# A change to a kernel

A Trainium2 kernel in Tile. Each change is traced through the code before it is run; then its result is given, and at the end why.

## The inputs

From the reference program:

~~~python
D_MODEL = 2048
BATCH = 1
SEQ = 256
DEPTH = 2
HEAD_DIM = 128
N_RET_HEADS = 6
N_ATT_HEADS = 6
N_GMLP_GROUPS = 4
RET_WIDTH = N_RET_HEADS * HEAD_DIM
ATT_WIDTH = N_ATT_HEADS * HEAD_DIM
GMLP_WIDTH = N_GMLP_GROUPS * HEAD_DIM
MIX_WIDTH = RET_WIDTH + ATT_WIDTH + GMLP_WIDTH
IN_SPLITS = (RET_WIDTH, RET_WIDTH, RET_WIDTH, RET_WIDTH,
             ATT_WIDTH, ATT_WIDTH, ATT_WIDTH,
             GMLP_WIDTH, GMLP_WIDTH)
IN_WIDTH = sum(IN_SPLITS)
RET_CHUNK = 128
ATT_BLOCK = 128
GMLP_CHUNK = 128
DILATED_PATTERNS = ((128, 1), (512, 4), (2048, 16))
D_FF = 5632
CONV_WIDTH = 3
ROPE_BASE = 10000.0
EPS = 1e-6
NEG_INF = -1e30
kernel_name = "hybrid_retention_dilated_gmlp_trunk"
_first_inputs = setup_inputs
_narrow_inputs = setup_inputs
~~~

The reference program's inputs, by name, type and shape:

~~~text
x: float32 [1, 256, 2048]
norm1_w: float32 [2, 2048]
w_in: float32 [2, 2048, 6400]
ret_norm_w: float32 [2, 768]
att_norm_w: float32 [2, 768]
gmlp_ln_w: float32 [2, 512]
gmlp_ws: float32 [2, 4, 128, 128]
gmlp_bs: float32 [2, 4, 128]
gmlp_out_w: float32 [2, 512]
w_out: float32 [2, 2048, 2048]
norm2_w: float32 [2, 2048]
w_up: float32 [2, 2048, 11264]
conv_w: float32 [2, 3, 11264]
conv_b: float32 [2, 11264]
w_down: float32 [2, 5632, 2048]
final_norm_w: float32 [2048]
~~~

## The kernel

This version passes the check below.

~~~python
from collections import deque
import concourse.bass as bass
import concourse.tile as tile
from concourse import mybir
from concourse.masks import make_identity
import concourse._compat as _compat
def _warn_once_fixed(msg, *args, **kwargs):
    kwargs.pop("level", None)
_compat.warn_once_per_call_stack = _warn_once_fixed
_compat.log.warn_once_per_call_stack = _warn_once_fixed
try:
    bass.log.warn_once_per_call_stack = _warn_once_fixed
except Exception:
    pass
F32 = mybir.dt.float32
F32R = mybir.dt.float32r
AF = mybir.ActivationFunctionType
ALU = mybir.AluOpType
AX = mybir.AxisListType
P = 128
D = 2048
S = 256
DEPTH = 2
H = 6
G = 4
DFF = 5632
NK = D // P
INW = 6400
UPW = 2 * DFF
NF = DFF // P
EPS = 1e-6
SCALE = P ** -0.5
RQ, RK, RV, RG, AQ, AK, AV, GU, GV = 0, 768, 1536, 2304, 3072, 3840, 4608, 5376, 5888
PIECE = 1024
PPC = 1
RAW = 5
CHUNK = PIECE * PPC
TOTAL = DEPTH * (D * INW + D * D + D * UPW + DFF * D) // P
NCHUNK = TOTAL // CHUNK
SLACK = 64
PLACES = ((32, 0), (0, 32))
LAYER_PIECES = TOTAL // PIECE // DEPTH
QK_PIECES = 2 * H * D // PIECE
AV_PIECES = H * D // PIECE
REST_PIECES = (2 * H + 2 * G) * D // PIECE
APART = 4
WARM = 7
FFN_PARTS = ((0, 16), (16, 32), (32, 44))
C_N1 = 0
C_N2 = C_N1 + DEPTH * NK
C_MIX = C_N2 + DEPTH * NK
C_FN = C_MIX + DEPTH * NK
C_BS = C_FN + NK
C_CONV = C_BS + DEPTH * G
NPAR = C_CONV + DEPTH * 88 * 4
K_LC = 0
K_RM = K_LC + 384
K_COS = K_RM + H * 256
K_SIN = K_COS + 256
NCST = K_SIN + 256
MIX_ROWS = [768 + i * P for i in range(6)] + [1536 + i * P for i in range(4)] + [i * P for i in range(6)]
Q_ATT, Q_GM, Q_RET = 0, 6, 10
def token_major(p):
    p %= LAYER_PIECES
    a, b = QK_PIECES + AV_PIECES, 2 * QK_PIECES + AV_PIECES
    return QK_PIECES <= p < a or b <= p < b + REST_PIECES
class Weights:
    def __init__(self, nc, stream, raw, hp, lp, ahead, step):
        self.nc, self.stream, self.raw, self.hp, self.lp = nc, stream, raw, hp, lp
        self.ahead, self.step = ahead, step
        self.plan = []
        self.pos = 0
        self.loaded = {}
        self.nload = 0
        self.parts = {}
        self.nsplit = 0
        self.npieces = TOTAL // PIECE
        self.stirred = False
        self.moved = 0
    def place(self, p):
        other = self.stirred and p - self.moved >= APART
        if other:
            self.stirred, self.moved = False, p
        a = PLACES[token_major(p)][other]
        return slice(a, a + PIECE)
    def load(self, upto):
        while self.nload < min(upto, NCHUNK):
            c = self.nload
            t = self.raw.tile([P, CHUNK], F32, name=f"raw{c}", tag="raw")
            self.nc.sync.dma_start(t, self.stream[c])
            self.loaded[c] = t
            self.nload += 1
    def first(self, c, *between):
        t = self.raw.tile([P, CHUNK], F32, name=f"raw{c}", tag="raw")
        for i, load in enumerate(between):
            load()
            sl = slice(i * CHUNK // 2, (i + 1) * CHUNK // 2)
            self.nc.sync.dma_start(t[:, sl], self.stream[c][:, sl])
        self.loaded[c] = t
        self.nload += 1
    def split_hi(self, p, halves=(0, 1)):
        c = p // PPC
        self.load(c + 1)
        src = self.loaded[c][:, (p % PPC) * PIECE : (p % PPC + 1) * PIECE]
        if p not in self.parts:
            at = self.place(p)
            hi = self.hp.tile([P, PIECE + SLACK], F32R, name=f"hi{p}", tag="hi")
            lo = self.lp.tile([P, PIECE + SLACK], F32R, name=f"lo{p}", tag="lo")
            self.parts[p] = (hi[:, at], lo[:, at], src)
        hi = self.parts[p][0]
        for h in self._halves(p, halves):
            self.nc.scalar.activation(hi[:, h], src[:, h], AF.Copy)
    def _halves(self, p, halves):
        if len(halves) == 2 and p:
            return [slice(0, PIECE)]
        return [slice(i * PIECE // 2, (i + 1) * PIECE // 2) for i in halves]
    def split_lo(self, p, halves=(0, 1)):
        hi, lo, src = self.parts[p]
        for h in self._halves(p, halves):
            self.nc.vector.tensor_tensor(lo[:, h], src[:, h], hi[:, h].bitcast(F32), op=ALU.subtract)
        if p % PPC == PPC - 1 and 1 in halves:
            self.loaded.pop(p // PPC)
            if p >= 2:
                self.load(p // PPC + RAW + 1)
    def take(self, mat, l, row, col, width):
        p, off = divmod(self.pos, PIECE)
        if off == 0:
            new = list(range(self.nsplit, min(p + (self.ahead if p >= 8 else 2 if p else 1) + 1, self.npieces)))
            self.nsplit += len(new)
            if p < 8:
                for q in new:
                    self.split_hi(q)
                    self.split_lo(q)
                self.step(0)
                self.step(1)
            else:
                self.step(0)
                self.step(1)
                for q in new:
                    self.split_hi(q)
                    self.split_lo(q)
            self.parts.pop(p - 1, None)
        assert off + width <= PIECE
        self.plan.append((mat, l, row, col, width))
        self.pos += width
        hi, lo, _ = self.parts[p]
        return hi[:, off : off + width], lo[:, off : off + width]
def trunk_kernel(tc, x0, xt, stream, par, cst, wst, lnw, out):
    from contextlib import ExitStack
    nc = tc.nc
    V, A, T, GP = nc.vector, nc.scalar, nc.tensor, nc.gpsimd
    ctx = ExitStack()
    with ctx:
        E = ctx.enter_context
        def pool(name, bufs=1):
            return E(tc.tile_pool(name=name, bufs=bufs))
        cp, xp, pp, qp = pool("cst"), pool("xres"), pool("px"), pool("qx")
        wk, fw = pool("mix"), pool("ffn")
        raw, hp, lp = pool("raw", RAW), pool("hi", 4), pool("lo", 4)
        ps = E(tc.tile_pool(name="ps", bufs=4, space=bass.MemoryType.PSUM))
        E(tc.manual_schedule())
        ev, bg = deque(), deque()
        WIDTH = 3
        fast = [False]
        def advance(q, n):
            for g in list(q)[:n]:
                try:
                    next(g)
                except StopIteration:
                    q.remove(g)
        def step(part):
            if part == 0:
                advance(ev, len(ev))
            else:
                if fast[0]:
                    advance(ev, len(ev))
                advance(bg, WIDTH)
        def until(cond):
            n = 0
            while not cond():
                n += 1
                assert n < 100
                step(0)
                step(1)
        def run(g):
            ev.append(g)
        W = Weights(nc, stream, raw, hp, lp, 3, step)
        live = [0]
        def matmul(*args, **kw):
            W.stirred = True
            T.matmul(*args, **kw)
        def transpose(*args):
            W.stirred = True
            T.transpose(*args)
        def mm():
            until(lambda: live[0] < 4)
            live[0] += 1
            return ps.tile([P, 512], F32, name="mm", tag="mm")
        def mt():
            return mm()[:, 0:S]
        def mx():
            return ps.tile([P, 512], F32, name="mx", tag="mx")
        ones = cp.tile([P, P], F32, name="ones")
        GP.memset(ones, 1.0)
        prm = cp.tile([P, NPAR], F32, name="prm")
        warm = cp.tile([P, 2], F32, name="warm")
        GP.memset(warm, 0.0)
        A.activation(warm, warm, AF.Copy)
        first = xp.tile([P, NK + 4 * S], F32, name="xg0", tag="xg0")
        XG = [first[:, NK:]] + [xp.tile([P, 4 * S], F32, name=f"xg{i}", tag=f"xg{i}") for i in range(1, 4)]
        X = [XG[j // 4][:, (j % 4) * S : (j % 4 + 1) * S] for j in range(NK)]
        h = NK + 2 * S
        W.first(0, lambda: nc.sync.dma_start(first[:, 0:h], x0[:, 0:h]), lambda: nc.sync.dma_start(first[:, h:], x0[:, h:]))
        W.load(2)
        nc.sync.dma_start(XG[1], xt[1])
        W.load(4)
        nc.sync.dma_start(XG[2], xt[2])
        nc.sync.dma_start(XG[3], xt[3])
        cs = cp.tile([P, NCST], F32, name="cs")
        ident = cp.tile([P, P], F32, name="ident")
        make_identity(nc, ident)
        mhalf = cp.tile([P, 12], F32, name="mhalf")
        GP.memset(mhalf, -0.5)
        hs_bufs = [cp.tile([P, S + 2], F32, name=f"hs{i}") for i in range(4)]
        for t in hs_bufs:
            GP.memset(t[:, 0:2], 0.0)
        LC = cs[:, K_LC : K_LC + 384]
        COS = cs[:, K_COS : K_COS + 256]
        SIN = cs[:, K_SIN : K_SIN + 256]
        t = mx()
        for _ in range(WARM):
            T.matmul(t[:, 0:P], ones, ones, start=True, stop=True)
        PX = [None] * NK
        QX = [None] * NK
        norm = {"n": 0}
        def pow_mhalf(dst, src, n, k):
            V.tensor_scalar(src, src, 1.0 / k, EPS, op0=ALU.mult, op1=ALU.add)
            GP.tensor_tensor(dst, src, mhalf[:, :n], op=ALU.pow)
        def split_hi(dst, src, w):
            A.activation(dst[:, 0:S], src, AF.Copy, scale=w)
        def split_lo(dst, src, w):
            V.scalar_tensor_tensor(dst[:, S : 2 * S], src, w, dst[:, 0:S].bitcast(F32),
                                   op0=ALU.mult, op1=ALU.subtract)
        def operand(j, wcol):
            w = first[:, j : j + 1] if wcol == C_N1 else prm[:, wcol + j : wcol + j + 1]
            p = pp.tile([P, 2 * S], F32R, name=f"p{j}", tag=f"p{j}")
            split_hi(p, X[j], w)
            yield
            split_lo(p, X[j], w)
            PX[j] = p
        def squares(j):
            if j == 0:
                norm["acc"] = cp.tile([P, S], F32, name="sqacc", tag="sqacc")
                norm["n"] = 0
                A.activation(norm["acc"], X[j], AF.Square)
            else:
                sq = temp()
                A.activation(sq, X[j], AF.Square)
                yield
                if j == NK - 1:
                    norm["end"] = sq
                else:
                    V.tensor_tensor(norm["acc"], norm["acc"], sq, op=ALU.add)
            norm["n"] += 1
        def weighted(m):
            A.activation(X[m], X[m], AF.Copy, scale=prm[:, C_FN + m : C_FN + m + 1])
            yield
        def both(*gens):
            gens = list(gens)
            while gens:
                for g in list(gens):
                    try:
                        next(g)
                    except StopIteration:
                        gens.remove(g)
                if gens:
                    yield
        def finish_norm(rot, final=False):
            while norm["n"] < NK:
                yield
            for _ in range(0 if final else 4 if W.pos < 10 * PIECE else 2):
                yield
            t = mx()
            for j in range(2):
                for i, part in enumerate((norm["acc"], norm["end"])):
                    matmul(t[:, j : j + 1], part[:, j * P : (j + 1) * P], ones[:, 0:1], start=i == 0, stop=i == 1)
            ms = cp.tile([P, 2], F32, name="ms", tag="ms")
            rcol = cp.tile([P, 2], F32, name="rcol", tag="rcol")
            V.tensor_scalar(ms, t[:, 0:2], 1.0 / D, EPS, op0=ALU.mult, op1=ALU.add)
            GP.tensor_tensor(rcol, ms, mhalf[:, 0:2], op=ALU.pow)
            diag = cp.tile([P, S], F32, name="diag", tag="diag")
            for j in range(2):
                V.tensor_scalar(diag[:, j * P : (j + 1) * P], ident, rcol[:, j : j + 1], None, op0=ALU.mult)
            yield
            t = mx()
            matmul(t[:, 0:S], ones, diag, start=True, stop=True)
            if final:
                rbc = t[:, 0:S]
            else:
                rbc = cp.tile([P, S], F32, name="rbc", tag="rbc")
                A.activation(rbc, t[:, 0:S], AF.Copy)
            norm["col"], norm["bc"] = rcol, rbc
            norm["ready"] = True
            if rot:
                for _ in range(12):
                    yield
                c = wk.tile([P, S], F32, name="cosr", tag="cosr")
                s = wk.tile([P, S], F32, name="sinr", tag="sinr")
                V.tensor_tensor(c, COS, rbc, op=ALU.mult)
                V.tensor_tensor(s, SIN, rbc, op=ALU.mult)
                norm["cos"], norm["sin"] = c, s
        def proj_t(mat, l, rows, cols, opnd, evac, lead):
            n = len(rows)
            groups = [list(range(lead))] + [[m] for m in range(lead, len(cols))]
            for g in groups:
                fast[0] = lead > 0 and W.pos > 0 and (len(g) > 1 or g[0] == len(cols) - 1)
                acc = {m: mt() for m in g}
                ends = [n] if len(g) == 1 else [4, 8, n] if W.pos == 0 else [8, n]
                for k0, k1 in zip([0] + ends, ends):
                    for m in g:
                        for k in range(k0, k1):
                            x = opnd(k)
                            hi, lo = W.take(mat, l, rows[k], cols[m], P)
                            xh, xl = x[:, 0:S], x[:, S : 2 * S]
                            terms = ((hi, xh), (hi, xl), (lo, xh)) if l == 0 else ((hi, xh), (lo, xh), (hi, xl))
                            for i, (w, v) in enumerate(terms):
                                T.matmul(acc[m], w, v, start=k == 0 and i == 0, stop=k == n - 1 and i == 2)
                        if k == n - 1:
                            run(evac(m, acc[m]))
        def moved(acc):
            t = temp()
            A.activation(t, acc, AF.Copy)
            live[0] -= 1
            return t
        def scaled(acc, out):
            if norm["ready"]:
                V.tensor_tensor(out, acc, norm["bc"], op=ALU.mult)
                live[0] -= 1
            else:
                t = moved(acc)
                yield
                yield from normed()
                V.tensor_tensor(out, t, norm["bc"], op=ALU.mult)
        def normed():
            while not norm["ready"]:
                yield
        def temp():
            return fw.tile([P, S], F32, name="t", tag="t", bufs=4)
        def proj_n(mat, l, col, width, evac):
            acc = [mm(), mm()]
            for k in range(NK):
                x = PX[k]
                hi, lo = W.take(mat, l, k * P, col, width)
                halves = [slice(c, c + S) for c in range(0, width, S)]
                for j in range(2):
                    xh, xl = x[:, j * P : (j + 1) * P], x[:, S + j * P : S + (j + 1) * P]
                    for i, (v, w) in enumerate(((xh, hi), (xh, lo), (xl, hi))):
                        for c in halves:
                            T.matmul(acc[j][:, c], v, w[:, c], start=k == 0 and i == 0 and c.start == 0,
                                     stop=k == NK - 1 and i == 2, skip_group_check=True)
            for j in range(2):
                evac(j, acc[j][:, 0:width])
                live[0] -= 1
        def p_of(k):
            until(lambda: PX[k] is not None)
            return PX[k]
        def q_of(k):
            until(lambda: QX[k] is not None)
            return QX[k]
        def mixed_block(slot, l, src, c0):
            t = mx()
            for j in range(2):
                transpose(t[:, j * P : (j + 1) * P], src[j][:, c0 : c0 + P], ident)
            q = qp.tile([P, 2 * S], F32R, name=f"q{slot}", tag=f"q{slot}")
            w = prm[:, C_MIX + l * NK + slot : C_MIX + l * NK + slot + 1]
            yield
            split_hi(q, t[:, 0:S], w)
            split_lo(q, t[:, 0:S], w)
            QX[slot] = q
        def attention(h, qk, av, done):
            for _ in range(h if h < WIDTH else 0):
                yield
            t = mx()
            q, k = qk[h][:, 0:S], qk[h][:, S : 2 * S]
            matmul(t[:, 0:P], q[:, 0:P], k[:, 0:P], start=True, stop=True)
            matmul(t[:, P : 3 * P], q[:, P : 2 * P], k, start=True, stop=True)
            yield
            s = wk.tile([P, 384], F32, name="s", tag="s", bufs=3)
            V.scalar_tensor_tensor(s, t[:, 0:384], SCALE, LC, op0=ALU.mult, op1=ALU.add)
            nm = wk.tile([P, 2], F32, name="nm", tag="nm", bufs=3)
            V.tensor_reduce(nm[:, 0:1], s[:, 0:P], axis=AX.X, op=ALU.max, negate=True)
            V.tensor_reduce(nm[:, 1:2], s[:, P:384], axis=AX.X, op=ALU.max, negate=True)
            yield
            den = wk.tile([P, 2], F32, name="den", tag="den", bufs=3)
            A.activation(s[:, 0:P], s[:, 0:P], AF.Exp, bias=nm[:, 0:1], accum_out=den[:, 0:1])
            A.activation(s[:, P:384], s[:, P:384], AF.Exp, bias=nm[:, 1:2], accum_out=den[:, 1:2])
            yield
            V.reciprocal(den, den)
            t = mx()
            for i in range(3):
                transpose(t[:, i * P : (i + 1) * P], s[:, i * P : (i + 1) * P], ident)
            yield
            pt = wk.tile([P, 384], F32, name="pt", tag="pt", bufs=3)
            A.activation(pt, t[:, 0:384], AF.Copy)
            yield
            c = slice(h * P, (h + 1) * P)
            t = mx()
            matmul(t[:, 0:P], pt[:, 0:P], av[0][:, c], start=True, stop=True)
            matmul(t[:, P : 2 * P], pt[:, P : 2 * P], av[0][:, c], start=True, stop=False)
            matmul(t[:, P : 2 * P], pt[:, 2 * P : 384], av[1][:, c], start=False, stop=True)
            yield
            for j in range(2):
                A.activation(av[j][:, c], t[:, j * P : (j + 1) * P], AF.Copy, scale=den[:, j : j + 1])
            done.append(h)
        def attention_out(l, av, done):
            while len(done) < H:
                yield
            yield from row_norm(av, 768)
            for h in range(H):
                bg.append(mixed_block(Q_ATT + h, l, av, h * P))
        def row_norm(src, n):
            ss = wk.tile([P, 2], F32, name="ss", tag="ss", bufs=2)
            for j in range(2):
                junk = wk.tile([P, 768], F32, name="junk", tag="junk")
                A.activation(junk[:, 0:n], src[j][:, 0:n], AF.Square, accum_out=ss[:, j : j + 1])
            yield
            r = wk.tile([P, 2], F32, name="rr", tag="rr", bufs=2)
            pow_mhalf(r, ss, 2, n)
            yield
            for j in range(2):
                V.tensor_scalar(src[j][:, 0:n], src[j][:, 0:n], r[:, j : j + 1], None, op0=ALU.mult)
            yield
        def retention(h, qk, rv, scale):
            t = mx()
            q, k = qk[h][:, 0:S], qk[h][:, S : 2 * S]
            matmul(t[:, 0:S], k[:, 0:P], q, start=True, stop=True)
            matmul(t[:, S : S + P], k[:, P : 2 * P], q[:, P : 2 * P], start=True, stop=True)
            yield
            m = cs[:, K_RM + h * S : K_RM + (h + 1) * S]
            s = wk.tile([P, 384], F32, name="rs", tag="pt", bufs=3)
            V.tensor_tensor(s[:, 0:S], t[:, 0:S], m, op=ALU.mult)
            V.tensor_tensor(s[:, S : S + P], t[:, S : S + P], m[:, 0:P], op=ALU.mult)
            yield
            c = slice(h * P, (h + 1) * P)
            t = mx()
            matmul(t[:, 0:P], s[:, 0:P], rv[0][:, c], start=True, stop=True)
            matmul(t[:, P : 2 * P], s[:, P : 2 * P], rv[0][:, c], start=True, stop=False)
            matmul(t[:, P : 2 * P], s[:, 2 * P : 384], rv[1][:, c], start=False, stop=True)
            yield
            for j in range(2):
                V.tensor_copy(rv[j][:, c], t[:, j * P : (j + 1) * P])
            yield
            ss = wk.tile([P, 2], F32, name="rss", tag="rss", bufs=3)
            for j in range(2):
                junk = wk.tile([P, 768], F32, name="junk", tag="junk")
                A.activation(junk[:, 0:P], rv[j][:, c], AF.Square, accum_out=ss[:, j : j + 1])
            yield
            r = wk.tile([P, 2], F32, name=f"rr{h}", tag=f"rr{h}")
            pow_mhalf(r, ss, 2, P)
            yield
            scale[h] = r
        def ret_out(l, rv, rg, scale, h):
            while h not in scale:
                yield
            r = scale[h]
            c = slice(h * P, (h + 1) * P)
            for j in range(2):
                V.scalar_tensor_tensor(rv[j][:, c], rv[j][:, c], r[:, j : j + 1], rg[j][:, c],
                                       op0=ALU.mult, op1=ALU.mult)
            yield
            yield from mixed_block(Q_RET + h, l, rv, h * P)
        def gmlp_v(gv, vsum, lw, done):
            V.tensor_scalar(vsum, vsum, -1.0 / 512, None, op0=ALU.mult)
            for j in range(2):
                V.tensor_scalar(gv[j], gv[j], vsum[:, j : j + 1], None, op0=ALU.add)
            yield
            vs = wk.tile([P, 2], F32, name="vs", tag="vs")
            for j in range(2):
                junk = wk.tile([P, 768], F32, name="junk", tag="junk")
                A.activation(junk[:, 0:512], gv[j], AF.Square, accum_out=vs[:, j : j + 1])
            yield
            r = wk.tile([P, 2], F32, name="vr", tag="vr")
            pow_mhalf(r, vs, 2, 512)
            yield
            for j in range(2):
                V.scalar_tensor_tensor(gv[j], gv[j], r[:, j : j + 1], lw, op0=ALU.mult, op1=ALU.mult)
            yield
            done.append(0)
        def gmlp(l, gu, gv, ws, done):
            while not done:
                yield
            yield
            for j in range(2):
                t = mx()
                for g in range(G):
                    c = slice(g * P, (g + 1) * P)
                    matmul(t[:, c], ws[:, c], gv[j][:, c], start=True, stop=True)
                yield
                for g in range(G):
                    c = slice(g * P, (g + 1) * P)
                    b = C_BS + l * G + g
                    V.scalar_tensor_tensor(gu[j][:, c], t[:, c], prm[:, b : b + 1], gu[j][:, c],
                                           op0=ALU.add, op1=ALU.mult)
            yield from row_norm(gu, 512)
            for g in reversed(range(G)):
                bg.appendleft(mixed_block(Q_GM + g, l, gu, g * P))
        def first_operands(i, a=0, b=4):
            for j in range(4 * i + a, 4 * i + b):
                yield from operand(j, C_N1)
        def all_of(g):
            for _ in g:
                pass
        def later_operands():
            def sq(i):
                gens = [squares(j) for j in range(4 * i, 4 * i + 4)]
                for g in gens:
                    next(g, None)
                for g in gens:
                    all_of(g)
            all_of(first_operands(1))
            yield
            sq(0)
            for i in (2, 3):
                all_of(first_operands(i))
            for i in (1, 2, 3):
                yield
                sq(i)
        def layer_params(l):
            ws = wk.tile([P, 512], F32, name="ws", tag="ws")
            lw = wk.tile([P, 512], F32, name="lw", tag="lw")
            norm["ws"], norm["lw"] = ws, lw
            for _ in range(8 if l == 0 else 1):
                yield
            if l == 0:
                nc.sync.dma_start(cs, cst)
                yield
                yield
                nc.sync.dma_start(prm, par)
                yield
                yield
            nc.sync.dma_start(ws, wst[l])
            nc.sync.dma_start(lw, lnw[l])
            GP.affine_select(ws, ws, pattern=[[0, G], [1, P]], compare_op=ALU.is_ge, fill=0.0, base=0,
                             channel_multiplier=-1)
        for i in range(2):
            all_of(first_operands(0, 2 * i, 2 * i + 2))
            W.split_hi(0, (i,))
            W.split_lo(0, (i,))
        W.nsplit = 1
        run(later_operands())
        for l in range(DEPTH):
            run(layer_params(l))
            norm["ready"] = False
            bg.append(finish_norm(True))
            allrows = [k * P for k in range(NK)]
            QX[:] = [None] * NK
            aqk, rqk = [None] * H, [None] * H
            def att_qk(m, acc):
                h, half = m // 2, m % 2
                if half == 0:
                    aqk[h] = qp.tile([P, 2 * S], F32, name=f"aqk{h}", tag=f"q{Q_ATT + h}")
                yield from scaled(acc, aqk[h][:, half * S : (half + 1) * S])
            proj_t("w_in", l, allrows, [c + h * P for h in range(H) for c in (AQ, AK)], p_of, att_qk, 4)
            fast[0] = False
            def col_evac(dst, c0, w, func, sums=None):
                def ev_n(j, acc):
                    until(lambda: norm["ready"])
                    kw = {} if sums is None else dict(accum_out=sums[:, j : j + 1])
                    A.activation(dst[j][:, c0 : c0 + w], acc, func, scale=norm["col"][:, j : j + 1], **kw)
                return ev_n
            def pair(name, w):
                return [wk.tile([P, w], F32, name=f"{name}{j}", tag=f"{name}{j}") for j in range(2)]
            av = pair("av", 768)
            for c0, w in ((0, 512), (512, 256)):
                proj_n("w_in", l, AV + c0, w, col_evac(av, c0, w, AF.Copy))
            adone = []
            for h in range(H):
                bg.append(attention(h, aqk, av, adone))
            bg.append(attention_out(l, av, adone))
            def ret_qk(m, acc):
                h, half = m // 2, m % 2
                if half == 0:
                    rqk[h] = qp.tile([P, 2 * S], F32, name=f"rqk{h}", tag=f"q{Q_RET + h}")
                o = rqk[h][:, half * S : (half + 1) * S]
                t = moved(acc)
                yield
                sw = wk.tile([P, S], F32, name="sw", tag="sw", bufs=2)
                A.activation(sw[0:64, :], t[64:128, :], AF.Copy)
                A.activation(sw[64:128, :], t[0:64, :], AF.Copy)
                V.tensor_tensor(o, t, norm["cos"], op=ALU.mult)
                yield
                V.tensor_tensor(sw, sw, norm["sin"], op=ALU.mult)
                V.tensor_tensor(o, o, sw, op=ALU.add)
            proj_t("w_in", l, allrows, [c + h * P for h in range(H) for c in (RQ, RK)], p_of, ret_qk, 0)
            rv = pair("rv", 768)
            for c0, w in ((0, 512), (512, 256)):
                proj_n("w_in", l, RV + c0, w, col_evac(rv, c0, w, AF.Copy))
            rscale = {}
            for h in range(H):
                bg.append(retention(h, rqk, rv, rscale))
            gv, gu = pair("gv", 512), pair("gu", 512)
            vsum = wk.tile([P, 2], F32, name="vsum", tag="vsum")
            proj_n("w_in", l, GV, 512, col_evac(gv, 0, 512, AF.Gelu_apprx_tanh, vsum))
            vdone = []
            bg.appendleft(gmlp_v(gv, vsum, norm["lw"], vdone))
            proj_n("w_in", l, GU, 512, col_evac(gu, 0, 512, AF.Gelu_apprx_tanh))
            bg.appendleft(gmlp(l, gu, gv, norm["ws"], vdone))
            rg = pair("rg", 768)
            for c0, w, heads in ((0, 512, range(0, 4)), (512, 256, range(4, 6))):
                proj_n("w_in", l, RG + c0, w, col_evac(rg, c0, w, AF.Silu))
                for h in heads:
                    bg.append(ret_out(l, rv, rg, rscale, h))
            def ev_out(wcol):
                def ev_x(m, acc):
                    V.tensor_tensor(X[m], X[m], acc, op=ALU.add)
                    live[0] -= 1
                    if wcol is not None:
                        yield
                        yield from both(squares(m), operand(m, wcol) if wcol >= 0 else weighted(m))
                return ev_x
            PX[:] = [None] * NK
            proj_t("w_out", l, MIX_ROWS, [m * P for m in range(NK)], q_of, ev_out(C_N2 + l * NK), 4)
            norm["ready"] = False
            bg.append(finish_norm(False))
            conv = C_CONV + l * 352
            def conv_col(ch, i):
                return prm[:, conv + ch * 4 + i : conv + ch * 4 + i + 1]
            hsn, an = [0], [0]
            A_TAGS = ("gu0", "gu1", "gv0", "gv1")
            def up_evac(f0):
                gate = {}
                def ev_up(m, acc):
                    f, val = f0 + m // 2, m % 2
                    ch = f + NF * val
                    hs = hs_bufs[hsn[0] % len(hs_bufs)]
                    hsn[0] += 1
                    yield from scaled(acc, hs[:, 2 : S + 2])
                    yield
                    a = wk.tile([P, 512], F32, name="a", tag=A_TAGS[an[0] % 4])[:, 0:S]
                    an[0] += 1
                    A.activation(a, hs[:, 2 : S + 2], AF.Identity, scale=conv_col(ch, 2), bias=conv_col(ch, 3))
                    yield
                    V.scalar_tensor_tensor(a, hs[:, 1 : S + 1], conv_col(ch, 1), a, op0=ALU.mult, op1=ALU.add)
                    V.scalar_tensor_tensor(a, hs[:, 0:S], conv_col(ch, 0), a, op0=ALU.mult, op1=ALU.add)
                    yield
                    if val == 0:
                        A.activation(a, a, AF.Silu)
                        gate[f] = a
                        return
                    V.tensor_tensor(a, a, gate.pop(f), op=ALU.mult)
                    yield
                    q = qp.tile([P, 2 * S], F32R, name=f"q{f - f0}", tag=f"q{f - f0}")
                    A.activation(q[:, 0:S], a, AF.Copy)
                    yield
                    V.tensor_tensor(q[:, S : 2 * S], a, q[:, 0:S].bitcast(F32), op=ALU.subtract)
                    QX[f - f0] = q
                return ev_up
            for i, (f0, f1) in enumerate(FFN_PARTS):
                last = i == len(FFN_PARTS) - 1
                QX[:] = [None] * NK
                cols = [c for f in range(f0, f1) for c in (f * P, DFF + f * P)]
                proj_t("w_up", l, allrows, cols, p_of, up_evac(f0), 4)
                wcol = None
                if last:
                    PX[:] = [None] * NK
                    wcol = C_N1 + (l + 1) * NK if l < DEPTH - 1 else -1
                proj_t("w_down", l, [f * P for f in range(f0, f1)], [m * P for m in range(NK)], q_of, ev_out(wcol), 4)
        norm["ready"] = False
        bg.append(finish_norm(False, True))
        until(lambda: norm["ready"])
        bc = norm["bc"][:, None, :].to_broadcast([P, 2, S])
        for q in range(8):
            o = XG[q // 2][:, (q % 2) * 512 : (q % 2 + 1) * 512]
            ov = o.rearrange("p (a b) -> p a b", a=2)
            V.tensor_tensor(ov, ov, bc, op=ALU.mult)
            nc.sync.dma_start(out[q], o)
        assert W.pos == TOTAL
        return W.plan
def _constants():
    import numpy as np
    c = np.zeros((P, NCST), np.float32)
    i = np.arange(P)
    d = i[:, None] - i[None, :]
    def count(d):
        n = ((d >= 0) & (d <= 128)).astype(np.int64)
        n += (d >= 0) & (d % 4 == 0)
        n += (d >= 0) & (d % 16 == 0)
        return np.where(n > 0, np.log(np.maximum(n, 1).astype(np.float64)), -1e30)
    c[:, K_LC : K_LC + 128] = count(d)
    c[:, K_LC + 128 : K_LC + 256] = count(d + 128)
    c[:, K_LC + 256 : K_LC + 384] = count(d)
    for h in range(H):
        lg = np.log1p(-(2.0 ** (-5.0 - h)))
        e = (-d).astype(np.float64)
        t = np.where(e >= 0, np.exp(np.maximum(e, 0) * lg), 0.0) * SCALE
        f = np.exp((128 + e) * lg) * SCALE
        c[:, K_RM + h * 256 : K_RM + h * 256 + 128] = t
        c[:, K_RM + h * 256 + 128 : K_RM + (h + 1) * 256] = f
    half = P // 2
    inv = (np.float32(10000.0) ** (-np.arange(half, dtype=np.float32) / np.float32(half))).astype(np.float32)
    ang = np.arange(S, dtype=np.float32)[None, :] * inv[:, None]
    co, si = np.cos(ang), np.sin(ang)
    c[:, K_COS : K_COS + S] = np.concatenate([co, co], 0)
    c[:, K_SIN : K_SIN + S] = np.concatenate([-si, si], 0)
    return c
def _pack(inputs, plan):
    import numpy as np
    a = {k: np.asarray(inputs[k]) for k in inputs}
    f32 = np.float32
    stream = np.empty((P, TOTAL), f32)
    pos = 0
    for mat, l, row, col, w in plan:
        stream[:, pos : pos + w] = a[mat][l, row : row + P, col : col + w]
        pos += w
    stream = np.ascontiguousarray(stream.reshape(P, NCHUNK, CHUNK).transpose(1, 0, 2))
    par = np.empty((P, NPAR), f32)
    def col(v):
        return v.reshape(-1, P).T
    for l in range(DEPTH):
        par[:, C_N1 + l * NK : C_N1 + (l + 1) * NK] = col(a["norm1_w"][l])
        par[:, C_N2 + l * NK : C_N2 + (l + 1) * NK] = col(a["norm2_w"][l])
        mixw = np.concatenate([a["att_norm_w"][l], a["gmlp_out_w"][l], a["ret_norm_w"][l]])
        par[:, C_MIX + l * NK : C_MIX + (l + 1) * NK] = col(mixw)
        par[:, C_BS + l * G : C_BS + (l + 1) * G] = a["gmlp_bs"][l].T
        cv = np.concatenate([a["conv_w"][l], a["conv_b"][l][None]], 0)
        par[:, C_CONV + l * 352 : C_CONV + (l + 1) * 352] = cv.reshape(4, 88, P).transpose(2, 1, 0).reshape(P, 352)
    par[:, C_FN : C_FN + NK] = col(a["final_norm_w"])
    n1 = col(a["norm1_w"][0])
    xt = np.ascontiguousarray(a["x"][0].T.reshape(4, 4, P, S).transpose(0, 2, 1, 3).reshape(4, P, 4 * S))
    wst = np.ascontiguousarray(a["gmlp_ws"].transpose(0, 3, 1, 2).reshape(DEPTH, P, 512))
    lnw = np.ascontiguousarray(np.broadcast_to(a["gmlp_ln_w"][:, None, :], (DEPTH, P, 512)))
    x0 = np.concatenate([n1, xt[0]], 1)
    return {"x0": x0, "xt": xt, "stream": stream, "par": par, "cst": _constants(), "wst": wst, "lnw": lnw}
_SHAPES = {"x0": (P, NK + 4 * S), "xt": (4, P, 4 * S), "stream": (NCHUNK, P, CHUNK), "par": (P, NPAR), "cst": (P, NCST),
           "wst": (DEPTH, P, 512), "lnw": (DEPTH, P, 512)}
def kernel(**inputs):
    import numpy as np
    import concourse.bacc as bacc
    from concourse.bass_utils import run_bass_kernel_spmd
    nc = bacc.Bacc("TRN2", target_bir_lowering=False, num_devices=1)
    args = [nc.dram_tensor(f"in_{k}_dram", s, F32, kind="ExternalInput").ap() for k, s in _SHAPES.items()]
    args.append(nc.dram_tensor("out_0_dram", (8, P, 512), F32, kind="ExternalOutput").ap())
    with tile.TileContext(nc) as tc:
        plan = trunk_kernel(tc, *args)
    arrays = {f"in_{k}_dram": v for k, v in _pack(inputs, plan).items()}
    r = run_bass_kernel_spmd(nc, [arrays], core_ids=[0])
    y = r.results[0]["out_0_dram"].reshape(8, P, 2, S).transpose(3, 0, 2, 1)
    return np.ascontiguousarray(y).reshape(1, S, D)
~~~

## The check

Each version is built for the chip and then run in the instruction-level simulator with its race detector on. The run must end, and the outputs must be finite and agree with the reference within bounds. A version can fail by a data race, a semaphore race, a deadlock, NaN or inf, wrong values, a read of memory that it has not written, or a refusal by the build. The simulator fills memory that was never written with NaN and refuses most reads of bytes that still belong to an earlier tile. Tile gives a tile its slot at its first write; tiles of one tag take their slots in the order in which the code first writes them, while other ready work may be reordered; a deadlock over slots is found when the kernel is built.

## Change 1, to the kernel above

~~~diff
--- before.py
+++ after.py
@@ -44,7 +44,7 @@
 AV_PIECES = H * D // PIECE
 REST_PIECES = (2 * H + 2 * G) * D // PIECE
 APART = 4
-WARM = 7
+WARM = 9
 FFN_PARTS = ((0, 16), (16, 32), (32, 44))
 C_N1 = 0
 C_N2 = C_N1 + DEPTH * NK
@@ -520,8 +520,11 @@
             all_of(first_operands(1))
             yield
             sq(0)
-            for i in (2, 3):
-                all_of(first_operands(i))
+            yield
+            yield
+            all_of(first_operands(2))
+            yield
+            all_of(first_operands(3))
             for i in (1, 2, 3):
                 yield
                 sq(i)
@@ -668,12 +671,22 @@
         norm["ready"] = False
         bg.append(finish_norm(False, True))
         until(lambda: norm["ready"])
-        bc = norm["bc"][:, None, :].to_broadcast([P, 2, S])
-        for q in range(8):
+        def product(eng, q, by):
             o = XG[q // 2][:, (q % 2) * 512 : (q % 2 + 1) * 512]
             ov = o.rearrange("p (a b) -> p a b", a=2)
-            V.tensor_tensor(ov, ov, bc, op=ALU.mult)
-            nc.sync.dma_start(out[q], o)
+            eng.tensor_tensor(ov, ov, by[:, None, :].to_broadcast([P, 2, S]), op=ALU.mult)
+            return o
+        for q in range(8):
+            if q == 6:
+                continue
+            o = product(V, q, norm["bc"])
+            if q == 0:
+                bc2 = cp.tile([P, S], F32, name="rbc", tag="rbc")
+                A.activation(bc2, norm["bc"], AF.Copy)
+                o2 = product(GP, 6, bc2)
+            (nc.scalar if q % 2 else nc.sync).dma_start(out[q], o)
+            if q == 3:
+                nc.sync.dma_start(out[6], o2)
         assert W.pos == TOTAL
         return W.plan
 def _constants():
~~~

### Trace

1. Hunks in order.
 - `WARM = 7` becomes 9: two more matmuls of `ones` into columns 0 to 127 of the first `mx()` tile.
 - `later_operands`: operand groups 2 and 3 move behind added yields, so the `squares` calls move too. This touches tags `p8` to `p15`, `sqacc` and `t` (4 slots).
 - Output tail: `product` on V or GP; `bc2` under tag `rbc`; `out[6]` from GP; DMAs on the sync and scalar queues.

2. WARM. Each warm-up matmul has `start=True, stop=True` and reads only `ones`, which `GP.memset(ones, 1.0)` writes beforehand. Nothing reads that PSUM tile, and it stays within one bank. Nine trips change only time.

3. Clock of the generators in group 0 of the first `proj_t`. A piece is 1024 columns and a take is 128, so there are 8 takes per piece. With `ends = [4, 8, n]` and four columns m, pieces 0-1 cover k 0-3, pieces 2-3 cover k 4-7, and pieces 4, 5, 6, 7 cover k 8-15 of m = 0, 1, 2, 3. Each piece start runs `step(0)` (all of `ev`) and `step(1)` (`bg`). `fast[0]` is false because `W.pos` is 0 when it is set.

4. Are operands ready in time under the new yields? Resumptions of `later_operands`:
 - piece 0: `first_operands(1)`;
 - piece 1: `sq(0)`;
 - piece 2: only a yield;
 - piece 3: `first_operands(2)`;
 - piece 4: `first_operands(3)`;
 - pieces 5, 6, 7: `sq(1)`, `sq(2)`, `sq(3)`.

 `p_of(8)` is called before the take of piece 4 and finds PX[8] from piece 3. `p_of(12)` comes after that take. No `until` loop runs, so no extra steps shift this count. Operand order is sound.

5. When does `finish_norm` run? It needs `norm["n"]` at 16. Before the change `sq(3)` ran in piece 4, the four yields fell in pieces 4 to 7, and the matmuls reading `norm["end"]` came in piece 8, with `norm["ready"]` in piece 9. Now `sq(3)` runs in piece 7. There `W.pos` is 7168, below 10240, so the four yields fall in pieces 7, 8, 9, 10. The matmuls reading `norm["end"]` come at the start of piece 11, and `rbc` with `norm["ready"]` in piece 12.

6. Who else uses tag `t`? `scaled` calls `moved`, hence `temp()`, when the norm is not ready. The evacuation of m = 0 is queued after piece 4, m = 1 after 5, m = 2 after 6, m = 3 after 7. They move out in pieces 5, 6, 7, 8. Call their tiles e0 to e3. Each lives until `V.tensor_tensor(out, t, norm["bc"], op=ALU.mult)`, which needs `rbc`.

 Old count: `end`, e0, e1, e2 hold all four slots. e3 in piece 8 waits only for `end`, whose PE read follows in the same piece's `step(1)`, behind matmuls of pieces already split. m = 4 ends after piece 9 and its evacuation runs in piece 10 with the norm ready, so it takes no temp. The old code fits exactly.

7. Does the shortage already stop `sq(2)` or `sq(3)`? `sq` writes four squares on ACT before their adds. In piece 6 e0 holds one slot, so the fourth square waits for the add of the first, on V. That add needs only the first square and `acc`. In piece 7 two slots are free, and squares 14 and 15 wait for adds 12 and 13. V is not behind ACT there, so these drain. e2 then takes the slot that square 14 leaves. Held after piece 7: e0, e1, e2, `end`.

8. Piece 8, new code. `step(0)` issues `A.activation(t, acc, AF.Copy)` for e3, a fifth tile. Its first possible slot is that of `end`, read by PE at the start of piece 11. What stands in front of that read on PE? The matmuls of pieces 8, 9 and 10. Up to p = 7 the lookahead is 2, so pieces through 9 have been split. At p = 8 the order is `step(0)`, `step(1)`, then `split_hi` of 10 and 11. So `split_hi(10)` stands behind e3 on ACT.

 In program order the cycle is: e3 on ACT waits for the slot of `end`; its release waits for the norm matmuls on PE; these stand behind the piece 10 matmuls; those wait for `hi10`, which ACT writes after e3. The Trainium skill gives ScalarE a strict FIFO queue, and says TensorE matmuls start and complete in program order.

9. Could the builder's order loosen this? The kernel enters `tc.manual_schedule()`, whose body is not printed. If ready ACT work could be lifted over e3, `split_hi(10)` would go first, the norm would complete, and the waiting temps would drain. PSUM would allow that: only the accumulators of m = 3, 4, 5 would be held among 4 `mm` slots at piece 11.

 If code order is kept per engine, a second cycle exists as well. m = 4 moves out in piece 10 with the norm not ready, needing a slot beyond e3's. That slot comes from e0, whose V multiply needs `rbc`, an ACT write of piece 12, behind that move. The kernel's hand-placed interleaving is meaningful only if the emitted order is the executed one, which favours the cycle.

10. Tail: `bc2`. The old `rbc` (one slot) is last read by the layer 1 `w_up` evacuations, long before. `A.activation(bc2, norm["bc"], AF.Copy)` reads the final PSUM tile, and V reads the same bank. Tile orders same-bank accesses by two engines, which the Trainium skill requires for ScalarE and VectorE. GP takes `bc2` from SBUF, never PSUM, so the operand is legal.

11. Tail: coverage. V does q = 0-5 and 7, GP does q = 6 on XG[3] columns 0 to 511, and q = 7 takes columns 512 to 1023. `out[6]` is sent at q == 3, after `o2` is assigned at q == 0. Each `out[q]` is written once; odd q uses the scalar queue, which is HWDGE. Tile tracks the tile accesses, so nothing here is unordered.

12. Weighing. The tail and warm-up close. The later `sq(3)` moves the release of `end` from piece 8 to piece 11 and the norm to piece 12, while evacuations take temps in pieces 5, 6, 7, 8, 10 and 12 from four slots. With code order kept, e3 is the first blocked write and the slot cycle is found at build. The remaining doubt is whether the unprinted scheduler lifts ACT work over it. Forecast: deadlock over the slots of tag `t`.

Verdict before the run: it deadlocks (chance of passing: 20 in 100).

### Result

The version deadlocked.

~~~text
DeadlockException: Deadlock detected!
Tile t_503 (needed by I-504, InstActivation from kernel.py::332) is waiting for a slot of tag 't' (without tag= or offset=, a tile's tag is its name) of pool 'ffn' (bufs=4); all of that tag's slots are held by t_387, t_431, t_469, t_475.
Tile raw15_509 (needed by I-510, InstDMACopy from kernel.py::90) is waiting for a slot of tag 'raw' of pool 'raw' (bufs=5); all of that tag's slots are held by raw10_288, raw11_330, raw12_372, raw13_417, raw14_461.
If the tiles on a line above must be live at the same time, raise bufs= for their tag or give some of them another tag.
  line 756, in kernel: with tile.TileContext(nc) as tc:
~~~

## Trying a fix

Step 8 found it: t_503 is e3, t_469 is `end`, t_387, t_431, t_475 are e0, e1, e2; raw15_509 waits behind `split_hi(10)`. The repair must read `end` in piece 8 again: one yield instead of four in `finish_norm`, keeping the spread operands.

~~~diff
--- before.py
+++ after.py
@@ -279,5 +279,5 @@
             while norm["n"] < NK:
                 yield
-            for _ in range(0 if final else 4 if W.pos < 10 * PIECE else 2):
+            for _ in range(0 if final else 1 if W.pos < 10 * PIECE else 2):
                 yield
             t = mx()
~~~

With `sq(3)` in piece 7 and one yield, the matmuls on `end` come in piece 8, behind only split pieces, so e3 gets its slot. The norm is ready in piece 9, before m = 4 moves out in piece 10, as in the passing version. No tile is added. The remaining risk is the output tail, which the deadlock hid: `bc2` under tag `rbc` and the GP product on XG[3]. Its operands and order look sound. Chance of passing: 90 in 100.

The patched version passed the check.

The run confirms the one-yield `finish_norm` and, with it, the untouched tail; the patched version was not run on a chip. The patch cures the fault for the check and keeps every hunk, giving up three yields before the norm. The try's "must read `end` in piece 8 again" is too strong: zero yields would read it in piece 7, and `bufs=6` for tag `t` would do by count; neither was run.

## Why change 1 failed

The rule is in the message: a tile waits while all of its tag's slots are held. With code order kept per engine, a slot cycle closes when each held slot's last reader needs work placed behind the waiting write on its own queue.

Before the change `sq(3)` ran at piece 4 and the four yields put the read of `end` at piece 8, behind matmuls whose pieces were all split. Those yields were harmless only because the squares came early.

On a chip. The build stops while the instructions are being ordered, so no program exists and nothing reaches a chip.

The trace in hindsight. The forecast was right; steps 5, 6 and 8 decided it. One slip: step 8's "Up to p = 7 the lookahead is 2" is 1 at p = 0; pieces through 9 are split by p = 7 either way.

Step 9 rested on the unprinted body of `tc.manual_schedule()`. The result settles it for this case: ACT work was not lifted over e3. Step 9's second cycle, m = 4's temp at piece 10 ahead of `rbc` at piece 12, is real by count but was not met first (not run alone); the patched version lacks it, since its norm is ready at piece 9. The tail and warm-up of steps 2, 10 and 11 remain in the patched version, which passed.

To carry over. When yields delay a generator in a hand-ordered kernel, recount at which step each shared-tag tile gets its last read, and whether an instruction that waits for that slot stands, on its own engine queue, in front of anything the read needs.
